# A change to a kernel

A Trainium2 kernel in raw Bass. Each change is traced through the code before it is run; then its result is given, and at the end why.

## The inputs

From the reference program:

~~~python
D_MODEL = 1024
BATCH = 1
SEQ = 512
DEPTH = 1
CHUNK = 64
MEM_LEN = 256
MIX_DIM = D_MODEL
GLA_HEADS = 4
GLA_DV = MIX_DIM // 2 // GLA_HEADS
GLA_DK = GLA_DV // 2
GLA_GATE_RANK = 16
GLA_TAU = 16.0
SB_HEADS = 8
SB_HD = MIX_DIM // 2 // SB_HEADS
SB_BLOCK = 128
MEM_HEADS = 4
MEM_HD = D_MODEL // MEM_HEADS
N_EXPERTS = 32
TOP_K = 4
D_EXPERT = D_MODEL
SWIGLU_LIMIT = 7.0
SWIGLU_ALPHA = 1.702
EXPERT_BLOCK = 128
EPS = 1e-5
Q_G = GLA_HEADS * GLA_DK
V_G = GLA_HEADS * GLA_DV
SB_W = SB_HEADS * SB_HD
IN_SPLITS = (Q_G, Q_G, V_G, GLA_GATE_RANK, V_G, SB_W, SB_W, SB_W)
IN_DIM = sum(IN_SPLITS)
IN_OFFSETS = tuple(int(v) for v in np.cumsum(IN_SPLITS)[:-1])
kernel_name = "hybrid_gla_stickbreak_moe_block"
_drawn_inputs = setup_inputs
def setup_inputs(seed: int = 0) -> dict:
    key = jax.random.key(seed)
    ks = jax.random.split(key, 24)
    def nrm(k, shape, scale):
        return jax.random.normal(k, shape, jnp.float32) * scale
    def gain(k, shape):
        return 1.0 + 0.05 * jax.random.normal(k, shape, jnp.float32)
    L = DEPTH
    return {
        'x': nrm(ks[0], (BATCH, SEQ, D_MODEL), 1.0),
        'mem': nrm(ks[1], (BATCH, MEM_LEN, D_MODEL), 1.0),
        'g_mix': gain(ks[2], (L, D_MODEL)),
        'w_in': nrm(ks[3], (L, D_MODEL, IN_DIM), D_MODEL ** -0.5),
        'w_gla_gate': nrm(ks[4], (L, GLA_GATE_RANK, Q_G), GLA_GATE_RANK ** -0.5),
        'b_gla_gate': nrm(ks[5], (L, Q_G), 0.5),
        'g_gla_head': gain(ks[6], (L, GLA_DV)),
        'w_out': nrm(ks[7], (L, MIX_DIM, D_MODEL), MIX_DIM ** -0.5),
        'g_mem_q': gain(ks[8], (L, D_MODEL)),
        'g_mem_kv': gain(ks[9], (L, D_MODEL)),
        'w_mq': nrm(ks[10], (L, D_MODEL, MEM_HEADS * MEM_HD), D_MODEL ** -0.5),
        'w_mk': nrm(ks[11], (L, D_MODEL, MEM_HEADS * MEM_HD), D_MODEL ** -0.5),
        'w_mv': nrm(ks[12], (L, D_MODEL, MEM_HEADS * MEM_HD), D_MODEL ** -0.5),
        'w_mo': nrm(ks[13], (L, MEM_HEADS * MEM_HD, D_MODEL), (MEM_HEADS * MEM_HD) ** -0.5),
        'g_ffn': gain(ks[14], (L, D_MODEL)),
        'w_router': nrm(ks[15], (L, D_MODEL, N_EXPERTS), D_MODEL ** -0.5),
        'b_router': nrm(ks[16], (L, N_EXPERTS), 0.01),
        'w_gu': nrm(ks[17], (L, N_EXPERTS, D_MODEL, 2 * D_EXPERT), D_MODEL ** -0.5),
        'b_gu': nrm(ks[18], (L, N_EXPERTS, 2 * D_EXPERT), 0.02),
        'w_down': nrm(ks[19], (L, N_EXPERTS, D_EXPERT, D_MODEL), D_EXPERT ** -0.5),
        'b_down': nrm(ks[20], (L, N_EXPERTS, D_MODEL), 0.02),
        'g_final': gain(ks[21], (D_MODEL,)),
    }
def setup_inputs(seed=0):
    import zlib
    import numpy as np
    out = dict(_drawn_inputs(seed))
    spreads = {}
    factors = {'b_gu': 5.846, 'b_down': 6.682}
    for name, (base, spread) in spreads.items():
        noise = np.random.default_rng([zlib.crc32(name.encode()), seed]).standard_normal(out[name].shape)
        drawn = base * np.exp(spread * noise) if base else spread * noise
        out[name] = __import__('jax').numpy.asarray(drawn.astype(out[name].dtype))
    for name, factor in factors.items():
        out[name] = (out[name] * factor).astype(out[name].dtype)
    return out
~~~

## The kernel

This version passes the check below. Parts that the changes do not touch are left out, as marked.

~~~python
from contextlib import ExitStack
import numpy as np
import concourse.bass as bass
from concourse import mybir
F32 = mybir.dt.float32
I32 = mybir.dt.int32
U32 = mybir.dt.uint32
ALU = mybir.AluOpType
ACT = mybir.ActivationFunctionType
AX = mybir.AxisListType
P = 128
T = 512
TT = T // P
D = 1024
KT = D // P
M = 256
MT_ = M // P
EPS = 1e-5
GLA_CHUNK = 64
N_CHUNKS = T // GLA_CHUNK
TAU = 16.0
SB_HEADS = 8
MEM_HEADS = 4
E = 32
K = 4
C = 96
OVER = T // C
MAX_ITEMS = E + T * K // C
COLS = MAX_ITEMS + 1
PADS = C
LIMIT = 7.0
ALPHA = 1.702
QG, KG, VG, GLR, RG, QS, KS, VS = 0, 256, 512, 1024, 1040, 1552, 2064, 2576
class Banks:
    def __init__(self):
        self.names, self.bank, self.taker, self.before = [], {}, {}, {}
        self.last, self.next = {}, 0
    def add(self, name, taker, pool=tuple(range(8))):
        b = pool[self.next % len(pool)]
        self.next += 1
        self.before[name] = self.last.get(b)
        self.last[b] = name
        self.names.append(name)
        self.bank[name], self.taker[name] = b, taker
    def filled(self, name):
        return self.names.index(name) + 1
    def emptied(self, name):
        n = self.names.index(name)
        return sum(self.taker[x] == self.taker[name] for x in self.names[:n + 1])
FILL = [
# ... lines 51 to 59 left out
DVE_FILL = {"kg", "gz", "U", "rg", "O"}
def plan_banks():
# ... lines 62 to 81 left out
        for half in range(2):
# ... lines 83 to 88 left out
        for half in range(2):
# ... lines 90 to 100 left out
    for h in range(MEM_HEADS):
        for dt in range(2):
            plan.add(("oc", h, dt), "act" if dt else "dve")
    for i in range(TT):
        for half in range(2):
# ... lines 106 to 113 left out
        for half in range(2):
            plan.add(("bd", i, half), "dve")
    return plan
SB_SEG = [(0, 0, 0), (1, 0, 512), (2, 0, 896), (2, 256, 1152)]
SB_COLS = 1280
def build(nc, x, mem, g_mix, w_in, w_gla_gate, b_gla_gate, g_gla_head, w_out, g_mem_q, g_mem_kv,
          w_mq, w_mk, w_mv, w_mo, g_ffn, w_router, b_router, w_gu, b_gu, w_down, b_down, g_final, out):
    plan = plan_banks()
    rows_dram = nc.dram_tensor("rows_scratch", [T, D], F32).ap()
    acc_dram = nc.dram_tensor("acc_scratch", [T + PADS, D], F32).ap()
    table_dram = nc.dram_tensor("table_scratch", [C * COLS, 2], F32).ap()
    with ExitStack() as ctx:
        def sb(name, shape, dt=F32):
            return ctx.enter_context(nc.sbuf_tensor(name, shape, dt))
        def sem(name):
            return ctx.enter_context(nc.semaphore(name))
        ring = sb("ring", [P, 6, 4096])
        scratch = ring[:, 4:6, :].rearrange("p a b -> p (a b)")
        X = sb("X", [P, TT, D])
        A = sb("A", [P, 4096])
        H = sb("H", [P, KT, T])
        MIX = sb("MIX", [P, KT, T])
        VSb = sb("VSb", [P, 2048])
        VGb = sb("VGb", [P, 2048])
        RGb = sb("RGb", [P, 2048])
        STb = sb("STb", [P, 2048])
        QGb = sb("QGb", [P, 1024])
        KDb = sb("KDb", [P, 1024])
        ident = sb("ident", [P, P])
        neg_tri = sb("neg_tri", [P, P])
        neg_ones = sb("neg_ones", [P, P])
        chunk_after = sb("chunk_after", [P, P])
        before = sb("before", [P, P])
        ones = sb("ones", [P, P])
        chunk_of = sb("chunk_of", [P, 2])
        one_col = sb("one_col", [P, 1])
        eps_col = sb("eps_col", [P, 1])
        bguT = sb("bguT", [P, 16, E])
        gcols = sb("gcols", [P, 4 * KT + 1])
        w_glr = sb("w_glr", [P, KT, 16])
        w_gate = sb("w_gate", [17, 256])
        ssq = sb("ssq", [P, 32])
        rstd = sb("rstd", [P, 32])
        decay = sb("decay", [P, 16])
        xn = A[:, :].rearrange("p (i d) -> p i d", i=TT)
        gain_rows = RGb[0:33, 0:P]
        bgu_rows = MIX[0:E, 0:4, :].rearrange("p a b -> p (a b)")
# ... lines 161 to 222 left out
        table = KDb[0:C, 0:2 * COLS].rearrange("p (n two) -> p n two", two=2)
        acc_row = KDb[0:C, 108:108 + COLS].bitcast(I32)
        src_row = KDb[0:C, 164:164 + COLS].bitcast(I32)
        item_expert = KDb[:, 220:220 + 64].bitcast(I32)
        n_items_i = KDb[:, 284:285].bitcast(I32)
        gather_idx = KDb[0:C, 286:287].bitcast(I32)
        scatter_idx = KDb[0:C, 287:288].bitcast(I32)
        gate_cur = KDb[0:C, 288:289]
        bias_cur = KDb[:, 296:312]
        src_f = KDb[0:C, 320:320 + COLS]
        x_rows = H[0:C, 0:2, :].rearrange("p a b -> p (a b)")
        y_rows = H[0:C, 2:4, :].rearrange("p a b -> p (a b)")
        g_fin = H[:, 4:6, :].rearrange("p a b -> p (a b)")
        fl = MIX[:, :, :].rearrange("p a b -> p (a b)")
        xsT = fl[:, 0:768].rearrange("p (k c) -> p k c", k=KT)
        actT = fl[:, 768:1536].rearrange("p (k c) -> p k c", k=KT)
        gate_h = fl[:, 1536:1920].rearrange("p (k c) -> p k c", k=4)
        lin_h = fl[:, 1920:2304].rearrange("p (k c) -> p k c", k=4)
        sig_h = fl[:, 2304:2688].rearrange("p (k c) -> p k c", k=4)
        psum = ctx.enter_context(nc.psum_tensor("psum", [P, 8, 512], F32))
        def bank(name):
            return psum[:, plan.bank[name], :]
        s_const = sem("constants_built")
        s_x = [sem(f"x_tile_loaded_{i}") for i in range(TT)]
        s_gain = sem("gain_rows_loaded")
        s_bgu = sem("b_gu_rows_loaded")
        s_small = sem("gla_small_loaded")
        s_mem = sem("mem_rows_loaded")
        s_route_w = sem("router_weights_loaded")
        s_bd = sem("b_down_loaded")
        s_gfin = sem("g_final_loaded")
        s_w = [sem(f"ring_slot_loaded_{s}") for s in range(6)]
        s_full = sem("psum_bank_filled")
        s_act_took = sem("bank_emptied_by_act")
        s_dve_took = sem("bank_emptied_by_dve")
# ... lines 258 to 279 left out
        s_prob = sem("probs_normalized")
        s_rowsout = sem("rows_stored")
        s_accinit = sem("accumulator_stored")
        s_x2b = sem("residual_with_bias_ready")
        s_negv = sem("top_value_negated")
        s_gexp = sem("gate_exp_ready")
        s_picks = sem("picks_ready")
        s_pay = sem("payload_ready")
        s_pref = sem("table_prefilled")
        s_tab = sem("table_scattered")
        s_tabl = sem("table_loaded")
        s_items = sem("items_ready")
        s_gidx = sem("gather_index_ready")
        s_xrow = sem("item_rows_gathered")
        s_xt = sem("item_rows_transposed")
        s_xs = sem("item_xT_ready")
        s_gu = sem("item_gu_bank_filled")
        s_gut = sem("item_gu_half_taken")
        s_gmin = sem("item_gate_clamped")
        s_sig = sem("item_exp_ready")
        s_actT = sem("item_act_half_ready")
        s_d0 = sem("item_down_first_half_used")
        s_y = sem("item_y_filled")
        s_gcur = sem("item_gate_column_ready")
        s_yrow = sem("item_y_rows_ready")
        s_sidx = sem("scatter_index_ready")
        s_scat = sem("item_rows_added")
        s_mstep = sem("item_dve_step")
        s_final = sem("final_tile_loaded")
        s_fss = sem("final_square_sum_ready")
        s_fout = sem("final_rows_ready")
        s_out = sem("output_stored")
        class Chain:
            def __init__(self, engine, semaphore):
                self.engine, self.sem, self.n = engine, semaphore, 0
            def inc(self, ins):
                self.n += 1
                ins.then_inc(self.sem, 1)
            def wait(self):
                self.engine.wait_ge(self.sem, self.n)
            def link(self, ins):
                self.inc(ins)
                self.wait()
        def wait_filled(eng, name):
            eng.wait_ge(s_full, plan.filled(name))
        def wait_emptied(eng, name):
            eng.wait_ge(s_act_took if plan.taker[name] == "act" else s_dve_took, plan.emptied(name))
        def cols(w, a, n=512):
            return w[0, :, a:a + n].rearrange("(k p) c -> p k c", p=P)
        def slot(s):
            return ring[:, s, :].rearrange("p (k c) -> p k c", k=KT)
        LOADS = [
# ... lines 332 to 340 left out
        LOADED = [sum(s == l[0] for l in LOADS) for s in range(6)]
        SLOT_FREED = {0: ("qm", 3), 1: ("qm", 7), 2: ("y2", 3, 0), 3: ("y2", 3, 1),
                      4: ("oc", 3, 1), 5: ("oc", 3, 1)}
        def wait_slot(eng, s, nth):
            eng.wait_ge(s_w[s], 16 * nth)
        ITEM = [(0, "gate0"), (1, "lin0"), (4, "gate1"), (5, "lin1"), (2, "down0"), (3, "down1")]
        def chunk_source(e, what):
            if what == "gate0":
                return w_gu[0, e, :, 0:512].rearrange("(k p) c -> p k c", p=P)
            if what == "gate1":
                return w_gu[0, e, :, 512:1024].rearrange("(k p) c -> p k c", p=P)
            if what == "lin0":
                return w_gu[0, e, :, 1024:1536].rearrange("(k p) c -> p k c", p=P)
            if what == "lin1":
                return w_gu[0, e, :, 1536:2048].rearrange("(k p) c -> p k c", p=P)
            h = 0 if what == "down0" else 512
            return w_down[0, e, h:h + 512, :].rearrange("(k p) c -> p k c", p=P)
        def chunk_place(s, what):
            if what.startswith("down"):
                return ring[:, s, :].rearrange("p (k c) -> p k c", k=4)
            return slot(s)
        block = ctx.enter_context(nc.Block())
        @block.sync
        def _(sp):
            for i in range(TT):
                sp.dma_start(X[:, i, :], x[0, i * P:(i + 1) * P, :]).then_inc(s_x[i], 16)
            for s, src, after in LOADS:
                if after is not None:
                    wait_filled(sp, after)
                sp.dma_start(slot(s), src).then_inc(s_w[s], 16)
            for s, what in ITEM:
                wait_filled(sp, SLOT_FREED[s])
                sp.dma_start(chunk_place(s, what), chunk_source(0, what)).then_inc(s_w[s], 16)
            sp.wait_ge(s_items, 1)
            n = sp.value_load(n_items_i[0:1, 0:1], min_val=E, max_val=MAX_ITEMS)
            with sp.Fori(1, n) as t:
                e = sp.value_load(item_expert[0:1, bass.ds(t, 1)], min_val=0, max_val=E - 1)
                for j, (s, what) in enumerate(ITEM):
                    if j < 4:
                        sp.wait_ge(s_gu, 4 * t - 3 + j)
                    elif j == 4:
                        sp.wait_ge(s_d0, t)
                    else:
                        sp.wait_ge(s_y, t)
                    sp.dma_start(chunk_place(s, what), chunk_source(e, what)).then_inc(s_w[s], 16)
        @block.tensor
        def _(pe):
            mm = nc.tensor.matmul
            def begin(name):
                b = plan.before[name]
                if b is not None:
                    wait_emptied(pe, b)
                return bank(name)
            def done(last):
                last.then_inc(s_full, 1)
            def contract(dst, lhs, rhs):
                for k in range(KT):
                    last = mm(dst, lhsT=lhs(k), rhs=rhs(k), start=k == 0, stop=k == KT - 1)
                return last
            pe.wait_ge(s_const, 1)
            pe.wait_ge(s_gain, 80)
            b = begin(("gcols",))
            done(nc.tensor.transpose(b[:, 0:33], gain_rows, ident[0:33, 0:33]))
            def transpose_rows(stage, src, count):
                for k in range(KT):
                    b = begin((stage, k))
                    for i in range(TT):
                        if k == 0:
                            pe.wait_ge(s_xn, count + i + 1)
                        last = nc.tensor.transpose(b[:, i * P:(i + 1) * P],
                                                   src[:, i, k * P:(k + 1) * P], ident[:, :])
                    done(last)
            transpose_rows("hT", xn, 0)
            for k in range(KT):
                wait_emptied(pe, ("hT", k))
# ... lines 416 to 433 left out
            def fill(g):
                kind = g[0]
                b = begin(g)
                if kind == "qg":
                    j = g[1]
                    wait_slot(pe, 3, 1)
                    done(contract(b, lambda k: slot(3)[:, k, j * P:(j + 1) * P], lambda k: H[:, k, :]))
                elif kind == "kg":
                    i = g[1]
                    pe.wait_ge(s_small, 48)
# ... lines 444 to 506 left out
            def sb_seg(h, i, skip=0):
                bk, col, _ = SB_SEG[i]
                n = T - (i + skip) * P
                return psum[:, 3 * (h % 2) + bk, col + skip * P:col + skip * P + n]
            def sb_scores(h):
                r, j = (h % 2) * 64, h // 2
                for i in range(TT):
                    last = mm(sb_seg(h, i), lhsT=ksT[r:r + 64, j, i * P:(i + 1) * P],
                              rhs=qsT[r:r + 64, j, i * P:T], start=SB_SEG[i][1] == 0, stop=True,
                              skip_group_check=True)
                last.then_inc(s_sbz, 1)
            def sb_suffix(h):
                pe.wait_ge(s_sbspm, h + 1)
                sp_ = sb_sp[h % 2]
                for i in range(TT):
                    for i2 in range(i, TT):
                        o = SB_SEG[i2][2]
                        last = mm(sb_seg(h, i, i2 - i), lhsT=(neg_tri if i2 == i else neg_ones)[:, :],
                                  rhs=sp_[:, o:o + T - i2 * P], start=False, stop=True,
                                  skip_group_check=True)
                last.then_inc(s_sbsuf, 1)
            def sb_out(h):
                b = begin(("av", h))
                pe.wait_ge(s_sbam, h + 1)
                r = (h % 2) * 64
                for i in range(TT):
                    o = SB_SEG[i][2]
                    last = mm(b[r:r + 64, i * P:T], lhsT=vs[:, i, h * 64:(h + 1) * 64],
                              rhs=sb_w[h % 2][:, o:o + T - i * P], start=i == 0, stop=i == TT - 1)
                done(last)
# ... lines 537 to 557 left out
            def project_out(stage, nth, order):
                for i in range(TT):
                    for half in range(2):
                        wait_slot(pe, 2 + half, nth)
                        b = begin((stage, i, half))
                        for n, f in enumerate(order):
                            last = mm(b, lhsT=MIX[:, f, i * P:(i + 1) * P], rhs=slot(2 + half)[:, f, :],
                                      start=n == 0, stop=n == KT - 1)
                        done(last)
# ... lines 567 to 634 left out
            for dt in range(2):
                wait_emptied(pe, ("oc", 3, dt))
            project_out("y2", 4, tuple(range(KT)))
            transpose_rows("h3T", xn, 2 * TT)
            for k in (6, 7):
                wait_emptied(pe, ("h3T", k))
# ... lines 641 to 651 left out
            for i in range(TT):
                for i2 in range(i + 1):
                    mm(b[:, i * E:(i + 1) * E], lhsT=(before if i2 == i else ones)[:, :],
                       rhs=picks[:, i2, :], start=i2 == 0, stop=i2 == i)
            for i in range(TT):
                last = mm(b[:, TT * E:(TT + 1) * E], lhsT=ones[:, :], rhs=picks[:, i, :], start=i == 0,
                          stop=i == TT - 1)
            done(last)
# ... lines 660 to 663 left out
            for i in range(TT):
                for half in range(2):
                    b = begin(("bd", i, half))
                    done(mm(b, lhsT=gate_eT[i * E:(i + 1) * E, :],
                            rhs=bdown[i * E:(i + 1) * E, half * 512:(half + 1) * 512],
                            start=True, stop=True))
            wait_emptied(pe, ("bd", 3, 1))
            def item_transpose(t):
                pe.wait_ge(s_xrow, 16 * (t + 1))
                for k in range(KT):
                    last = nc.tensor.transpose(psum[:, 4 + k // 4, (k % 4) * C:(k % 4 + 1) * C],
                                               x_rows[:, k * P:(k + 1) * P], ident[0:C, 0:C])
                last.then_inc(s_xt, 1)
            def item_up(t):
                first = isinstance(t, int)
                pe.wait_ge(s_xs, t + 1)
                for j, (s, _) in enumerate(ITEM[:4]):
                    pe.wait_ge(s_w[s], 16 * (LOADED[s] + 1 + t))
                    if not first:
                        pe.wait_ge(s_gut, 2 * t - 1 + j // 2)
                    for f in range(4):
                        for k in range(KT):
                            last = mm(psum[:, j, f * C:(f + 1) * C], lhsT=slot(s)[:, k, f * P:(f + 1) * P],
                                      rhs=xsT[:, k, :], start=k == 0, stop=k == KT - 1)
                    last.then_inc(s_gu, 1)
            def item_down(t, first=False):
                if not first:
                    pe.wait_ge(s_yrow, t)
                for fk in range(KT):
                    s = ITEM[4 + fk // 4][0]
                    if fk % 4 == 0:
                        pe.wait_ge(s_actT, 2 * t + 1 + fk // 4)
                        pe.wait_ge(s_w[s], 16 * (LOADED[s] + 1 + t))
                    for half in range(2):
                        last = mm(psum[0:C, 6 + half, :], lhsT=actT[:, fk, :],
                                  rhs=chunk_place(s, "down")[:, fk % 4, half * 512:(half + 1) * 512],
                                  start=fk == 0, stop=fk == KT - 1)
                    if fk == 3:
                        last.then_inc(s_d0, 1)
                last.then_inc(s_y, 1)
            pe.wait_ge(s_items, 1)
            n = pe.value_load(n_items_i[0:1, 0:1], min_val=E, max_val=MAX_ITEMS)
            item_transpose(0)
            item_up(0)
            item_transpose(1)
            item_down(0, first=True)
            with pe.Fori(1, n) as t:
                item_up(t)
                item_transpose(t + 1)
                item_down(t)
        @block.scalar
        def _(act):
            ch = Chain(act, s_act)
            go = nc.scalar.activation
            nc.scalar.preload_act_table_set("natural_log_exp_and_others")
            for n, g in enumerate((g_mix, g_mem_q, g_mem_kv, g_ffn)):
                act.dma_start(gain_rows[n * KT:(n + 1) * KT, :],
                              g[0, :].rearrange("(k p) -> k p", p=P)).then_inc(s_gain, 16)
# ... lines 722 to 726 left out
            def took(name, ins):
                assert plan.taker[name] == "act"
                ch_took[0] += 1
                assert plan.emptied(name) == ch_took[0], name
                ins.then_inc(s_act_took, 1)
            ch_took = [0]
            def power_half(dst, src, n):
                ch.link(go(dst, src, ACT.Ln, bias=eps_col[:, :], scale=1.0 / n))
                return go(dst, dst, ACT.Exp, scale=-0.5)
            def norm_rows(base, col):
                for i in range(TT):
                    base(i)
                    ch.link(go(xn[:, i, :], X[:, i, :], ACT.Square, accum_out=ssq[:, col + i:col + i + 1]))
                    ch.link(power_half(rstd[:, col + i:col + i + 1], ssq[:, col + i:col + i + 1], D))
                    go(xn[:, i, :], X[:, i, :], ACT.Copy,
                       scale=rstd[:, col + i:col + i + 1]).then_inc(s_xn, 1)
            act.wait_ge(s_const, 1)
            def x_loaded(i):
                act.wait_ge(s_x[i], 16)
            norm_rows(x_loaded, 0)
            def scaled_by_gain(name, dst, gain, k):
                wait_filled(act, name)
                took(name, go(dst, bank(name), ACT.Copy, scale=gcols[:, gain * KT + k:gain * KT + k + 1]))
            wait_emptied(act, ("gcols",))
            for k in range(1, KT, 2):
                scaled_by_gain(("hT", k), H[:, k, :], 0, k)
            for j in (1, 3):
                wait_filled(act, ("qs", j))
                took(("qs", j), go(qsT[:, j, :], bank(("qs", j)), ACT.Copy, scale=0.125))
            for j in (1, 3):
                wait_filled(act, ("ks", j))
                took(("ks", j), go(ksT[:, j, :], bank(("ks", j)), ACT.Copy))
            wait_filled(act, ("bgu",))
            took(("bgu",), go(bguT[:, :, :].rearrange("p f e -> p (f e)"), bank(("bgu",)), ACT.Copy))
# ... lines 761 to 804 left out
            def sb_log(h):
                act.wait_ge(s_sbz, h + 1)
                if h >= 2:
                    wait_filled(act, ("av", h - 2))
                b0 = 3 * (h % 2)
                w = sb_w[h % 2]
                ch.inc(go(w[:, 0:512], psum[:, b0, :], ACT.Abs))
                ch.link(go(w[:, 512:SB_COLS].rearrange("p (a b) -> p a b", a=2),
                           psum[:, b0 + 1:b0 + 3, 0:384], ACT.Abs))
                ch.link(go(w, w, ACT.Exp, scale=-1.0))
                go(w, w, ACT.Ln, bias=one_col[:, :]).then_inc(s_sbln, 1)
            def sb_exp(h):
                act.wait_ge(s_sbsuf, h + 1)
                act.wait_ge(s_sbsp, h + 1)
                b0 = 3 * (h % 2)
                w = sb_w[h % 2]
                ch.inc(go(w[:, 0:512], psum[:, b0, :], ACT.Exp))
                go(w[:, 512:SB_COLS].rearrange("p (a b) -> p a b", a=2), psum[:, b0 + 1:b0 + 3, 0:384],
                   ACT.Exp).then_inc(s_sba, 1)
# ... lines 824 to 851 left out
            def res1(i):
                act.wait_ge(s_res, i + 1)
            norm_rows(res1, 4)
            for c in (1, 3):
                wait_filled(act, ("km", c))
                took(("km", c), go(kmT[:, 2 * c:2 * c + 2, :].rearrange("p a b -> p (a b)"),
                                   bank(("km", c)), ACT.Copy))
            for mi in range(MT_):
                wait_filled(act, ("vm", mi, 1))
                took(("vm", mi, 1), go(vm[:, mi, 512:1024], bank(("vm", mi, 1)), ACT.Copy))
            wait_filled(act, ("mT", 3))
            for q in range(TT):
# ... lines 864 to 867 left out
            for j in (1, 3, 5, 7):
                wait_filled(act, ("qm", j))
                took(("qm", j), go(qmT[:, j, :], bank(("qm", j)), ACT.Copy, scale=1.0 / 16.0))
            for i in range(TT):
                for hp in range(2):
# ... lines 873 to 882 left out
            for h in range(MEM_HEADS):
                wait_filled(act, ("pT", h, 1))
                took(("pT", h, 1), go(probsT[:, h, 1, :], bank(("pT", h, 1)), ACT.Copy))
            for h in range(MEM_HEADS):
                wait_filled(act, ("oc", h, 1))
                took(("oc", h, 1), go(MIX[:, 2 * h + 1, :], bank(("oc", h, 1)), ACT.Copy))
            def res2(i):
                act.wait_ge(s_res, TT + i + 1)
            wait_filled(act, ("y2", 0, 0))
            norm_rows(res2, 8)
            for i in range(TT):
                act.wait_ge(s_xn, 2 * TT + i + 1)
                act.dma_start(rows_dram[i * P:(i + 1) * P, :], xn[:, i, :]).then_inc(s_rowsout, 16)
            for k in range(1, KT, 2):
                scaled_by_gain(("h3T", k), H[:, k, :], 3, k)
            act.wait_ge(s_negv, 1)
            for i in range(TT):
                ins = go(gate4[:, i, :], top_v[:, i, 0:K], ACT.Exp, bias=neg_v0[:, i:i + 1],
                         accum_out=gsum[:, i:i + 1])
                if i < TT - 1:
                    ch.inc(ins)
            ins.then_inc(s_gexp, 1)
            for i in range(TT):
                act.wait_ge(s_x2b, i + 1)
                act.dma_start(acc_dram[i * P:(i + 1) * P, :], X[:, i, :]).then_inc(s_accinit, 16)
            act.dma_start(g_fin, g_final.rearrange("(a d) -> a d", a=1).broadcast_to([P, D]))\
                .then_inc(s_gfin, 16)
            def item(t):
                first = isinstance(t, int)
                for half in range(2):
                    act.wait_ge(s_gmin, 2 * t + 1 + half)
                    if not (first and half == 0):
                        act.wait_ge(s_actT, 2 * t + half)
                    go(sig_h, gate_h, ACT.Exp, scale=-ALPHA).then_inc(s_sig, 1)
                if not first:
                    act.wait_ge(s_yrow, t)
                go(gate_cur, table[:, bass.ds(t, 1), 1], ACT.Copy).then_inc(s_gcur, 1)
                act.wait_ge(s_gcur, t + 1)
                act.wait_ge(s_y, t + 1)
                if not first:
                    act.wait_ge(s_scat, 16 * t)
                go(y_rows.rearrange("p (a b) -> p a b", a=2), psum[0:C, 6:8, :], ACT.Copy,
                   scale=gate_cur).then_inc(s_yrow, 1)
            act.wait_ge(s_items, 1)
            n = act.value_load(n_items_i[0:1, 0:1], min_val=E, max_val=MAX_ITEMS)
            item(0)
            with act.Fori(1, n) as t:
                item(t)
            act.wait_ge(s_scat, 16 * n)
            for i in range(TT):
                act.dma_start(X[:, i, :], acc_dram[i * P:(i + 1) * P, :]).then_inc(s_final, 16)
                act.wait_ge(s_final, 16 * (i + 1))
            for i in range(TT):
                ch.link(go(xn[:, i, :], X[:, i, :], ACT.Square, accum_out=ssq[:, i:i + 1]))
                power_half(rstd[:, i:i + 1], ssq[:, i:i + 1], D).then_inc(s_fss, 1)
            for i in range(TT):
                act.wait_ge(s_fout, i + 1)
                act.dma_start(out[0, i * P:(i + 1) * P, :], xn[:, i, :]).then_inc(s_out, 16)
            act.wait_ge(s_out, 16 * TT)
        @block.vector
        def _(dve):
            ch = Chain(dve, s_dve)
            v = nc.vector
            n_took = [0]
            def took(name, ins):
                assert plan.taker[name] == "dve"
                n_took[0] += 1
                assert plan.emptied(name) == n_took[0], name
                ins.then_inc(s_dve_took, 1)
            def copy_out(name, dst, scale=None):
                wait_filled(dve, name)
                if scale is None:
                    took(name, v.tensor_copy(dst, bank(name)))
                else:
                    took(name, v.tensor_scalar(dst, bank(name), scale, None, ALU.mult))
            wait_filled(dve, ("gcols",))
            took(("gcols",), v.tensor_copy(gcols[:, :], bank(("gcols",))[:, 0:33]))
# ... lines 960 to 968 left out
            def sb_softplus(h):
                dve.wait_ge(s_sbln, h + 1)
                b0 = 3 * (h % 2)
                w, s_ = sb_w[h % 2], sb_sp[h % 2]
                ch.inc(v.scalar_tensor_tensor(s_[:, 0:512], psum[:, b0, :], 0.0, w[:, 0:512],
                                              ALU.max, ALU.add))
                v.scalar_tensor_tensor(s_[:, 512:SB_COLS].rearrange("p (a b) -> p a b", a=2),
                                       psum[:, b0 + 1:b0 + 3, 0:384], 0.0,
                                       w[:, 512:SB_COLS].rearrange("p (a b) -> p a b", a=2),
                                       ALU.max, ALU.add).then_inc(s_sbsp, 1)
            def gla_gate(tp):
                dve.wait_ge(s_dve_took, n_took[0])
                ch.wait()
                dve.wait_ge(s_ogr, tp + 1)
                for i in (2 * tp, 2 * tp + 1):
                    for h in range(4):
                        c = 16 + 4 * i + h
                        ins = v.scalar_tensor_tensor(og[:, i, h, :], og[:, i, h, :], rstd[:, c:c + 1],
                                                     rg[:, i, h * P:(h + 1) * P], ALU.mult, ALU.mult)
                        if (i % 2, h) != (1, 3):
                            ch.inc(ins)
                ins.then_inc(s_og, 1)
            def fill(g):
                if plan.taker[g] != "dve":
                    if g == ("gs", 1):
                        for j in range(2):
                            wait_emptied(dve, ("gs", j))
                        for i in range(2):
                            ins = v.tensor_tensor(kd[:, 2 * i:2 * i + 2, :], kd[:, 2 * i:2 * i + 2, :],
                                                  kg[:, 2 * i:2 * i + 2, 16:272], ALU.mult)
                            if i == 0:
                                ch.inc(ins)
# ... lines 1001 to 1018 left out
                elif kind == "gz":
                    j = g[1]
                    took(g, v.tensor_copy(log_a[:, 2 * j:2 * j + 2, :].rearrange("p i c -> p (i c)"), b))
                    if j == 1:
                        la = log_a.rearrange("p i c -> p (i c)")
                        dve.wait_ge(s_gzln, 1)
                        v.scalar_tensor_tensor(la, la, 0.0, KDb[:, :], ALU.min,
                                               ALU.subtract).then_inc(s_loga, 1)
                elif kind == "U":
                    if g[1] % 2 == 0:
# ... lines 1029 to 1074 left out
            def add_residual(stage):
                for i in range(TT):
                    for half in range(2):
                        wait_filled(dve, (stage, i, half))
                        o = half * 512
                        ins = v.tensor_tensor(X[:, i, o:o + 512], X[:, i, o:o + 512],
                                              bank((stage, i, half)), ALU.add)
                        took((stage, i, half), ins)
                    dve.wait_ge(s_dve_took, n_took[0])
                    dve.sem_inc(s_res, 1)
# ... lines 1085 to 1103 left out
            def normalize(i):
                for hp in range(2):
                    wait_emptied(dve, ("sc", i, hp))
                ch.link(v.reciprocal(row_sum[:, 4 * i:4 * i + 4], row_sum[:, 4 * i:4 * i + 4]))
                v.tensor_tensor(probs[:, i, :, :], probs[:, i, :, :],
                                row_sum[:, 4 * i:4 * i + 4].unsqueeze(2).broadcast_to([P, 4, M]),
                                ALU.mult).then_inc(s_prob, 1)
            for i in range(TT):
                for hp in range(2):
# ... lines 1113 to 1135 left out
            ch.wait()
            v.tensor_single_scalar(neg_v0, top_v[:, :, 0], -1.0, ALU.mult).then_inc(s_negv, 1)
            for i in range(TT):
                ch.inc(v.max_index(top_i[:, i, :].bitcast(U32), top_v[:, i, :], logits[:, i, :]))
# ... lines 1140 to 1162 left out
            for j in range(2, OVER + 1):
                ch.link(v.scalar_tensor_tensor(over_e, count, float(C * j), over_e, ALU.is_gt, ALU.add))
            ch.link(v.tensor_tensor(over_m, earlier_e, over_e.unsqueeze(1).broadcast_to([P, E, E]), ALU.mult))
            ch.link(v.reduce_sum(over_before, over_m, AX.X))
            ch.link(v.tensor_tensor(over_upto, over_before, over_e, ALU.add))
            ch.link(v.tensor_single_scalar(block_f, rk, float(C), ALU.is_ge))
            for j in range(2, OVER + 1):
                ch.link(v.scalar_tensor_tensor(block_f, rk, float(C * j), block_f, ALU.is_ge, ALU.add))
            ch.link(v.scalar_tensor_tensor(slot_f, block_f, float(-C), rk, ALU.mult, ALU.add))
            ch.link(v.tensor_single_scalar(has_f, block_f, 1.0, ALU.is_ge))
            ch.link(v.tensor_tensor(item_f, block_f, over_before.unsqueeze(1).broadcast_to([P, TT, E]), ALU.add))
            ch.link(v.tensor_tensor(item_f, item_f, iota_e.unsqueeze(1).broadcast_to([P, TT, E]),
                                    ALU.subtract))
            ch.link(v.tensor_single_scalar(item_f, item_f, float(E - 1), ALU.add))
            ch.link(v.tensor_tensor(item_f, item_f, has_f, ALU.mult))
            ch.link(v.tensor_tensor(item_f, item_f, iota_e.unsqueeze(1).broadcast_to([P, TT, E]), ALU.add))
            ch.link(v.scalar_tensor_tensor(slot_f, slot_f, float(COLS), item_f, ALU.mult, ALU.add))
            for i in range(TT):
                ch.inc(v.tensor_tensor(oh_dest[:, K * i:K * i + K, :], onehot[:, K * i:K * i + K, :],
                                       slot_f[:, i, :].unsqueeze(1).broadcast_to([P, K, E]), ALU.mult))
            ch.wait()
            ch.link(v.reduce_sum(dest_f, oh_dest, AX.X))
# ... lines 1185 to 1195 left out
            ch.inc(v.tensor_copy(item_expert[:, 0:MAX_ITEMS], item_e[:, 0:MAX_ITEMS]))
            ch.link(v.tensor_copy(n_items_i, n_items_f))
            for i in range(TT):
                for half in range(2):
                    wait_filled(dve, ("bd", i, half))
                    o = half * 512
                    took(("bd", i, half), v.tensor_tensor(X[:, i, o:o + 512], X[:, i, o:o + 512],
                                                          bank(("bd", i, half)), ALU.add))
                dve.wait_ge(s_dve_took, n_took[0])
                dve.sem_inc(s_x2b, 1)
            dve.wait_ge(s_tabl, 16)
            ch.inc(v.tensor_copy(acc_row, table[:, :, 0]))
            ch.link(v.tensor_scalar_min(src_f, table[:, :, 0], float(T - 1)))
            ch.link(v.tensor_copy(src_row, src_f))
            dve.sem_inc(s_items, 1)
            PER_ITEM = 13
            def item(t):
                first = isinstance(t, int)
                steps = [0]
                def link(ins):
                    steps[0] += 1
                    ins.then_inc(s_mstep, 1)
                    dve.wait_ge(s_mstep, PER_ITEM * t + steps[0])
                e = 0 if first else dve.value_load(item_expert[0:1, bass.ds(t, 1)], min_val=0, max_val=E - 1)
                dve.wait_ge(s_xt, t + 1)
                gb = gcols[:, 3 * KT:4 * KT]
                for u in range(2):
                    ins = v.tensor_tensor(xsT[:, 4 * u:4 * u + 4, :],
                                          psum[:, 4 + u, 0:4 * C].rearrange("p (k c) -> p k c", k=4),
                                          gb[:, 4 * u:4 * u + 4].unsqueeze(2).broadcast_to([P, 4, C]),
                                          ALU.mult)
                    if u == 0:
                        steps[0] += 1
                        ins.then_inc(s_mstep, 1)
                ins.then_inc(s_xs, 1)
                link(v.tensor_copy(bias_cur, bguT[:, :, bass.ds(e, 1)].rearrange("p f o -> p (f o)")))
                for half in range(2):
                    gbank = psum[:, 2 * half, 0:4 * C].rearrange("p (k c) -> p k c", k=4)
                    lbank = psum[:, 2 * half + 1, 0:4 * C].rearrange("p (k c) -> p k c", k=4)
                    bg = bias_cur[:, 4 * half:4 * half + 4].unsqueeze(2).broadcast_to([P, 4, C])
                    bl = bias_cur[:, 8 + 4 * half:12 + 4 * half].unsqueeze(2).broadcast_to([P, 4, C])
                    dve.wait_ge(s_gu, 4 * t + 2 * half + 1)
                    link(v.tensor_tensor(gate_h, gbank, bg, ALU.add))
                    v.tensor_scalar_min(gate_h, gate_h, LIMIT).then_inc(s_gmin, 1)
                    dve.wait_ge(s_gu, 4 * t + 2 * half + 2)
                    v.tensor_tensor(lin_h, lbank, bl, ALU.add).then_inc(s_gut, 1)
                    dve.wait_ge(s_gut, 2 * t + half + 1)
                    link(v.tensor_scalar(lin_h, lin_h, LIMIT, -LIMIT, ALU.min, ALU.max))
                    dve.wait_ge(s_sig, 2 * t + half + 1)
                    link(v.tensor_scalar_add(sig_h, sig_h, 1.0))
                    link(v.reciprocal(sig_h, sig_h))
                    link(v.tensor_tensor(gate_h, gate_h, sig_h, ALU.mult))
                    if half == 0 and not first:
                        dve.wait_ge(s_y, t)
                    ins = v.scalar_tensor_tensor(actT[:, 4 * half:4 * half + 4, :], lin_h, 1.0, gate_h,
                                                 ALU.add, ALU.mult)
                    ins.then_inc(s_actT, 1)
                    dve.wait_ge(s_actT, 2 * t + half + 1)
                assert steps[0] <= PER_ITEM
                while steps[0] < PER_ITEM:
                    steps[0] += 1
                    dve.sem_inc(s_mstep, 1)
            n = dve.value_load(n_items_i[0:1, 0:1], min_val=E, max_val=MAX_ITEMS)
            item(0)
            with dve.Fori(1, n) as t:
                item(t)
            dve.wait_ge(s_gfin, 16)
            for i in range(TT):
                dve.wait_ge(s_fss, i + 1)
                v.scalar_tensor_tensor(xn[:, i, :], X[:, i, :], rstd[:, i:i + 1], g_fin, ALU.mult,
                                       ALU.mult).then_inc(s_fout, 1)
        @block.gpsimd
        def _(pool):
# ... lines 1269 to 1279 left out
            def keep(tile, cmp, cm, step, base=0):
                ch.inc(g.affine_select(out=tile, in_=tile, compare_op=cmp, fill=0.0, base=base,
                                       pattern=[[step, P]], channel_multiplier=cm))
# ... lines 1283 to 1297 left out
            def mask(buf):
                for i in range(TT):
                    o = SB_SEG[i][2]
                    ins = g.affine_select(out=buf[:, o:o + P], in_=buf[:, o:o + P], compare_op=ALU.is_gt,
                                          fill=0.0, base=0, pattern=[[1, P]], channel_multiplier=-1)
                    if i < TT - 1:
                        ch.inc(ins)
                return ins
            def mask_softplus(h):
                pool.wait_ge(s_sbsp, h + 1)
                mask(sb_sp[h % 2]).then_inc(s_sbspm, 1)
# ... lines 1309 to 1335 left out
            def gather(t):
                if isinstance(t, int) and t == 0:
                    ch.link(g.tensor_copy(gather_idx, src_row[:, 0:1]))
                else:
                    pool.wait_ge(s_xt, t)
                    g.tensor_copy(gather_idx, src_row[:, bass.ds(t, 1)]).then_inc(s_gidx, 1)
                pool.wait_ge(s_rowsout, 16 * TT)
                if not (isinstance(t, int) and t == 0):
                    pool.wait_ge(s_gidx, t)
                g.indirect_dma_start(out=x_rows, out_offset=None, in_=rows_dram[:, :],
                                     in_offset=bass.IndirectOffsetOnAxis(gather_idx, 0))\
                    .then_inc(s_xrow, 16)
            def scatter(t):
                if not (isinstance(t, int) and t == 0):
                    pool.wait_ge(s_scat, 16 * t)
                g.tensor_copy(scatter_idx, acc_row[:, bass.ds(t, 1)]).then_inc(s_sidx, 1)
                pool.wait_ge(s_accinit, 16 * TT)
                pool.wait_ge(s_sidx, t + 1)
                pool.wait_ge(s_yrow, t + 1)
                g.indirect_dma_start(out=acc_dram[:, :],
                                     out_offset=bass.IndirectOffsetOnAxis(scatter_idx, 0),
                                     in_=y_rows, in_offset=None, compute_op=ALU.add).then_inc(s_scat, 16)
            gather(0)
            gather(1)
            scatter(0)
            with pool.Fori(1, n) as t:
                gather(t + 1)
                scatter(t)
            pool.wait_ge(s_scat, 16 * n)
_INS = ["x", "mem", "g_mix", "w_in", "w_gla_gate", "b_gla_gate", "g_gla_head", "w_out", "g_mem_q",
        "g_mem_kv", "w_mq", "w_mk", "w_mv", "w_mo", "g_ffn", "w_router", "b_router", "w_gu", "b_gu",
        "w_down", "b_down", "g_final"]
def kernel(**inputs):
# ... lines 1369 to 1372 left out
    for name in _INS:
        a = np.ascontiguousarray(inputs[name])
        arrays[f"in_{name}"] = a
        args.append(nc.dram_tensor(f"in_{name}", a.shape, mybir.dt.from_np(a.dtype), kind="ExternalInput").ap())
    args.append(nc.dram_tensor("out", (1, T, D), F32, kind="ExternalOutput").ap())
# ... lines 1378 to 1381 left out
~~~

## The check

Each version is built for the chip and then run in the instruction-level simulator with its race detector on. The run must end, and the outputs must be finite and agree with the reference within bounds. A version can fail by a data race, a semaphore race, a deadlock, NaN or inf, wrong values, a read of memory that it has not written, or a refusal by the build. The simulator fills memory that was never written with NaN and refuses most reads of bytes that still belong to an earlier tile.

## Change 1, to the kernel above

~~~diff
--- before.py
+++ after.py
@@ -3,6 +3,7 @@
 import concourse.bass as bass
 from concourse import mybir
 F32 = mybir.dt.float32
+F32R = mybir.dt.float32r
 I32 = mybir.dt.int32
 U32 = mybir.dt.uint32
 ALU = mybir.AluOpType
@@ -129,14 +130,17 @@
             return ctx.enter_context(nc.semaphore(name))
         ring = sb("ring", [P, 6, 4096])
         scratch = ring[:, 4:6, :].rearrange("p a b -> p (a b)")
+        x_at = nc.sbuf_base
         X = sb("X", [P, TT, D])
         A = sb("A", [P, 4096])
         H = sb("H", [P, KT, T])
         MIX = sb("MIX", [P, KT, T])
+        v_at = nc.sbuf_base
         VSb = sb("VSb", [P, 2048])
         VGb = sb("VGb", [P, 2048])
         RGb = sb("RGb", [P, 2048])
         STb = sb("STb", [P, 2048])
+        q_at = nc.sbuf_base
         QGb = sb("QGb", [P, 1024])
         KDb = sb("KDb", [P, 1024])
         ident = sb("ident", [P, P])
@@ -235,10 +239,14 @@
         g_fin = H[:, 4:6, :].rearrange("p a b -> p (a b)")
         fl = MIX[:, :, :].rearrange("p a b -> p (a b)")
         xsT = fl[:, 0:768].rearrange("p (k c) -> p k c", k=KT)
-        actT = fl[:, 768:1536].rearrange("p (k c) -> p k c", k=KT)
+        act_f = fl[:, 768:1152].rearrange("p (k c) -> p k c", k=4)
         gate_h = fl[:, 1536:1920].rearrange("p (k c) -> p k c", k=4)
         lin_h = fl[:, 1920:2304].rearrange("p (k c) -> p k c", k=4)
         sig_h = fl[:, 2304:2688].rearrange("p (k c) -> p k c", k=4)
+        wd_hi = nc.alloc_sbuf_tensor_at("wd_hi", [P, KT, D], F32R, offset=x_at)
+        wd_lo = nc.alloc_sbuf_tensor_at("wd_lo", [P, KT, D], F32R, offset=v_at)
+        act_hi = sb("act_hi", [P, KT, C], F32R)
+        act_lo = nc.alloc_sbuf_tensor_at("act_lo", [P, KT, C], F32R, offset=q_at)
         psum = ctx.enter_context(nc.psum_tensor("psum", [P, 8, 512], F32))
         def bank(name):
             return psum[:, plan.bank[name], :]
@@ -298,14 +306,14 @@
         s_gmin = sem("item_gate_clamped")
         s_sig = sem("item_exp_ready")
         s_actT = sem("item_act_half_ready")
-        s_d0 = sem("item_down_first_half_used")
+        s_whi = sem("item_down_hi_ready")
+        s_wlo = sem("item_down_lo_ready")
         s_y = sem("item_y_filled")
         s_gcur = sem("item_gate_column_ready")
         s_yrow = sem("item_y_rows_ready")
         s_sidx = sem("scatter_index_ready")
         s_scat = sem("item_rows_added")
         s_mstep = sem("item_dve_step")
-        s_final = sem("final_tile_loaded")
         s_fss = sem("final_square_sum_ready")
         s_fout = sem("final_rows_ready")
         s_out = sem("output_stored")
@@ -378,11 +386,17 @@
                 for j, (s, what) in enumerate(ITEM):
                     if j < 4:
                         sp.wait_ge(s_gu, 4 * t - 3 + j)
-                    elif j == 4:
-                        sp.wait_ge(s_d0, t)
                     else:
-                        sp.wait_ge(s_y, t)
+                        sp.wait_ge(s_whi, 4 * t - 6 + 2 * (j - 3))
+                        sp.wait_ge(s_wlo, 4 * t - 6 + 2 * (j - 3))
                     sp.dma_start(chunk_place(s, what), chunk_source(e, what)).then_inc(s_w[s], 16)
+            sp.wait_ge(s_scat, 16 * n)
+            for i in range(TT):
+                sp.dma_start(X[:, i, :], acc_dram[i * P:(i + 1) * P, :]).then_inc(s_x[i], 16)
+            for i in range(TT):
+                sp.wait_ge(s_fout, i + 1)
+                sp.dma_start(out[0, i * P:(i + 1) * P, :], xn[:, i, :]).then_inc(s_out, 16)
+            sp.wait_ge(s_out, 16 * TT)
         @block.tensor
         def _(pe):
             mm = nc.tensor.matmul
@@ -690,16 +704,16 @@
                 if not first:
                     pe.wait_ge(s_yrow, t)
                 for fk in range(KT):
-                    s = ITEM[4 + fk // 4][0]
                     if fk % 4 == 0:
                         pe.wait_ge(s_actT, 2 * t + 1 + fk // 4)
-                        pe.wait_ge(s_w[s], 16 * (LOADED[s] + 1 + t))
-                    for half in range(2):
-                        last = mm(psum[0:C, 6 + half, :], lhsT=actT[:, fk, :],
-                                  rhs=chunk_place(s, "down")[:, fk % 4, half * 512:(half + 1) * 512],
-                                  start=fk == 0, stop=fk == KT - 1)
-                    if fk == 3:
-                        last.then_inc(s_d0, 1)
+                    if fk % 2 == 0:
+                        pe.wait_ge(s_whi, 4 * t + fk // 2 + 1)
+                        pe.wait_ge(s_wlo, 4 * t + fk // 2 + 1)
+                    for n, (a, w) in enumerate(((act_hi, wd_hi), (act_hi, wd_lo), (act_lo, wd_hi))):
+                        for half in range(2):
+                            last = mm(psum[0:C, 6 + half, :], lhsT=a[:, fk, :],
+                                      rhs=w[:, fk, half * 512:(half + 1) * 512],
+                                      start=fk == 0 and n == 0, stop=fk == KT - 1 and n == 2)
                 last.then_inc(s_y, 1)
             pe.wait_ge(s_items, 1)
             n = pe.value_load(n_items_i[0:1, 0:1], min_val=E, max_val=MAX_ITEMS)
@@ -910,6 +924,13 @@
             def item(t):
                 first = isinstance(t, int)
                 for half in range(2):
+                    if not first and half == 0:
+                        act.wait_ge(s_y, t)
+                    s = ITEM[4 + half][0]
+                    act.wait_ge(s_w[s], 16 * (LOADED[s] + 1 + t))
+                    for u in range(2):
+                        go(wd_hi[:, 4 * half + 2 * u:4 * half + 2 * u + 2, :],
+                           chunk_place(s, "down")[:, 2 * u:2 * u + 2, :], ACT.Copy).then_inc(s_whi, 1)
                     act.wait_ge(s_gmin, 2 * t + 1 + half)
                     if not (first and half == 0):
                         act.wait_ge(s_actT, 2 * t + half)
@@ -923,22 +944,17 @@
                     act.wait_ge(s_scat, 16 * t)
                 go(y_rows.rearrange("p (a b) -> p a b", a=2), psum[0:C, 6:8, :], ACT.Copy,
                    scale=gate_cur).then_inc(s_yrow, 1)
+            act.wait_ge(s_rowsout, 16 * TT)
+            act.wait_ge(s_accinit, 16 * TT)
             act.wait_ge(s_items, 1)
             n = act.value_load(n_items_i[0:1, 0:1], min_val=E, max_val=MAX_ITEMS)
             item(0)
             with act.Fori(1, n) as t:
                 item(t)
-            act.wait_ge(s_scat, 16 * n)
-            for i in range(TT):
-                act.dma_start(X[:, i, :], acc_dram[i * P:(i + 1) * P, :]).then_inc(s_final, 16)
-                act.wait_ge(s_final, 16 * (i + 1))
-            for i in range(TT):
+            for i in range(TT):
+                act.wait_ge(s_x[i], 32)
                 ch.link(go(xn[:, i, :], X[:, i, :], ACT.Square, accum_out=ssq[:, i:i + 1]))
                 power_half(rstd[:, i:i + 1], ssq[:, i:i + 1], D).then_inc(s_fss, 1)
-            for i in range(TT):
-                act.wait_ge(s_fout, i + 1)
-                act.dma_start(out[0, i * P:(i + 1) * P, :], xn[:, i, :]).then_inc(s_out, 16)
-            act.wait_ge(s_out, 16 * TT)
         @block.vector
         def _(dve):
             ch = Chain(dve, s_dve)
@@ -1208,7 +1224,7 @@
             ch.link(v.tensor_scalar_min(src_f, table[:, :, 0], float(T - 1)))
             ch.link(v.tensor_copy(src_row, src_f))
             dve.sem_inc(s_items, 1)
-            PER_ITEM = 13
+            PER_ITEM = 16
             def item(t):
                 first = isinstance(t, int)
                 steps = [0]
@@ -1234,6 +1250,13 @@
                     lbank = psum[:, 2 * half + 1, 0:4 * C].rearrange("p (k c) -> p k c", k=4)
                     bg = bias_cur[:, 4 * half:4 * half + 4].unsqueeze(2).broadcast_to([P, 4, C])
                     bl = bias_cur[:, 8 + 4 * half:12 + 4 * half].unsqueeze(2).broadcast_to([P, 4, C])
+                    s = ITEM[4 + half][0]
+                    for u in range(2):
+                        dve.wait_ge(s_whi, 4 * t + 2 * half + u + 1)
+                        k = 4 * half + 2 * u
+                        v.tensor_tensor(wd_lo[:, k:k + 2, :], chunk_place(s, "down")[:, 2 * u:2 * u + 2, :],
+                                        wd_hi[:, k:k + 2, :].bitcast(F32), ALU.subtract)\
+                            .then_inc(s_wlo, 1)
                     dve.wait_ge(s_gu, 4 * t + 2 * half + 1)
                     link(v.tensor_tensor(gate_h, gbank, bg, ALU.add))
                     v.tensor_scalar_min(gate_h, gate_h, LIMIT).then_inc(s_gmin, 1)
@@ -1245,11 +1268,10 @@
                     link(v.tensor_scalar_add(sig_h, sig_h, 1.0))
                     link(v.reciprocal(sig_h, sig_h))
                     link(v.tensor_tensor(gate_h, gate_h, sig_h, ALU.mult))
-                    if half == 0 and not first:
-                        dve.wait_ge(s_y, t)
-                    ins = v.scalar_tensor_tensor(actT[:, 4 * half:4 * half + 4, :], lin_h, 1.0, gate_h,
-                                                 ALU.add, ALU.mult)
-                    ins.then_inc(s_actT, 1)
+                    hi, lo = (a[:, 4 * half:4 * half + 4, :] for a in (act_hi, act_lo))
+                    link(v.scalar_tensor_tensor(act_f, lin_h, 1.0, gate_h, ALU.add, ALU.mult))
+                    link(v.tensor_copy(hi, act_f))
+                    v.tensor_tensor(lo, act_f, hi.bitcast(F32), ALU.subtract).then_inc(s_actT, 1)
                     dve.wait_ge(s_actT, 2 * t + half + 1)
                 assert steps[0] <= PER_ITEM
                 while steps[0] < PER_ITEM:
~~~

### Trace

1. Hunks in order.
- `F32R` is named.
- `x_at`, `v_at` and `q_at` record `nc.sbuf_base` before X, VSb and QGb.
- `actT` goes. `act_f` (fl 768:1152), `wd_hi` at X, `wd_lo` at VSb, a new `act_hi`, and `act_lo` at QGb come in.
- `s_d0` and `s_final` go; `s_whi` and `s_wlo` arrive.
- SP: the waits before the down loads change, and SP takes over the final loads and stores.
- PE: `item_down` runs three products per half and waits on `s_whi`/`s_wlo`.
- ACT: per half, two Copy conversions from ring slot 2 or 3. It also waits for `s_rowsout` and `s_accinit`, and its final DMAs leave.
- DVE: `PER_ITEM` becomes 16, the low parts are written, the split of the activations is added, and the `s_y` wait is removed.

2. Overlay sizes. `wd_hi` is 8·1024·4 = 32768 bytes. X and A follow each other at 16384 each, so it ends exactly at H. `wd_lo` is 32768, equal to VSb, VGb, RGb and STb at 8192 each. `act_lo` is 8·96·4 = 3072 inside QGb's 4096, so KDb with `table`, `acc_row` and `bias_cur` stays untouched.

3. Space. The printed allocations are ring 98304, X, A, H and MIX 65536, four V buffers 32768, QGb and KDb 8192, six squares 3072, small columns 16, bguT 2048, gcols 132, w_glr 512, w_gate 1024, and ssq, rstd and decay 320. The sum is 211924, and `act_hi` makes it 214996. The Trainium skill's SBUF page gives 224 KiB active and about 208 KiB (212992) after the descriptor scratch. The new total is 2004 bytes above that figure. The scratch reserve is not fixed by a printed line, since construction of `nc` falls in the partly left out `kernel`. A refusal is a real possibility, but it is not established by the printed code.

4. Are the overlaid bytes still in use when the items begin? X is read by the `acc_dram` stores and A by the `rows_dram` stores. ACT waits `s_accinit` 64 and `s_rowsout` 64 before its first conversion. DVE's adds into X precede `s_x2b`, which precedes those stores. For `wd_lo`, DVE's own routing work and the bd takes precede `s_items`, and its first write also follows `s_whi`. The left-out views cannot be listed, but no printed item line reads any of them.

5. Reuse of the down weights across items. ACT for t = 1 waits `s_y` 1, so PE has finished item 0 with `wd_hi`. DVE writes `wd_lo` only after `s_whi` ≥ 4t+1, which lies behind that same `s_y` wait. The removed DVE wait before the activation store is therefore covered: `act_hi` and `act_lo` are written later in DVE's program than the `s_whi` wait.

6. Counts on DVE. One step goes to the first xsT multiply and one to `bias_cur`. Each half has gate add, clamp, plus one, reciprocal, gate product, `act_f` and the hi copy: 7. The total is 2 + 14 = 16, equal to `PER_ITEM`. The lo subtraction increments `s_actT` and DVE waits 2t+half+1, so `act_f` is free before half 1 overwrites it.

7. PE waits. Item 0, fk = 0, 2, 4, 6 waits 1, 2, 3, 4 on both semaphores, matching the pair of planes written each time. Item 5 waits 21 to 24. `start` holds only at fk 0, n 0 for each half, each in its own bank. `n` in that loop is local to `item_down`, so the Fori bound is unaffected.

8. Operands. ACT and DVE write SBUF at F32R, 4-byte elements. DVE reads `hi` through `bitcast(F32)`, so the residual is against the stored value. Both matmul operands are F32R and PSUM remains F32. No page forbids these forms; the Trainium skill does not say how F32R rounds.

9. Now the SP refill of slots 2 and 3. The lines are `sp.wait_ge(s_whi, 4 * t - 6 + 2 * (j - 3))` and the same for `s_wlo`. ITEM index j = 4 is slot 2, down0; j = 5 is slot 3, down1. Do these protect the previous item's readers?
- t = 1, j = 4: the value is 4 − 6 + 2 = 0. Item 0's readers of slot 2 raise `s_whi` and `s_wlo` to 1 and 2. The wait is met by nothing at all.
- t = 1, j = 5: the value is 2, while item 0's readers of slot 3 produce 3 and 4.
- t = 5, j = 4: 16, while item 4's slot-2 readers produce 17 and 18. j = 5: 18, against 19 and 20.
- Last trip, t = n−1: the same lag of two.

10. Could another wait order it? Before j = 4, SP has waited `s_gu` 4t, so PE finished `item_up(t-1)`. That function waits `s_xs`, `s_w` of slots 0, 1, 4, 5, and for later items `s_gut` up to 2t−2 (in terms of this t). None of these follows ACT's conversion of slot 2 for item t−1 or DVE's subtraction from it. At t = 1, `item_up(0)` skips `s_gut` altogether. The old `s_d0`/`s_y` waits did provide this order, and they are gone. The DMA write into slot 2 for item 1 is thus unordered with ACT's `chunk_place(s, "down")` read and DVE's read for item 0.

11. A side effect on the same slot: nothing makes SP see the previous down load finished before issuing the next. ACT's `s_w[2]` threshold could then be met with increments of two loads, which the Trainium skill's DMA page warns about when DMAs share a semaphore. This is secondary to the unordered write.

12. Final phase. SP waits `s_scat` 16n, which follows `s_yrow` and so PE's last `item_down`, before refilling X. ACT waits `s_x[i]` 32, and the first-load 16 was consumed long before. DVE raises `s_fout` and SP stores. This part is ordered.

13. Weighing. The refill of slots 2 and 3 lags its readers by two counts on every trip and has no other order, so a race detector should report it at the first loop trip. Likely timing might even keep values right, but the order is absent. The space total is the rival, earlier if it applies, yet it depends on a reserve not printed. The forecast is a data race on the ring slots.

Verdict before the run: it fails with a data race (chance of passing: 4 in 100).

### Result

The version was refused by the build.

~~~text
AssertionError: ran out of SBUF while allocating tensor act_hi (dt.float32r[128, 8, 96]); need 3072B, have 800B (base=228544, top=229344)
  line 1400, in kernel: build(nc, *args)
  line 248, in build: act_hi = sb("act_hi", [P, KT, C], F32R)
  line 128, in sb: return ctx.enter_context(nc.sbuf_tensor(name, shape, dt))
~~~

## Trying a fix

Step 3's total overran: `act_hi` needs 3072 bytes and 800 remain between base 228544 and top 229344, so it must overlay the old `actT`, with `act_f` moved onto dead `lin_h`. Step 9's short waits hide behind this refusal; slots 2 and 3 need counts 4t-2 and 4t on both semaphores.

~~~diff
--- before.py
+++ after.py
@@ -135,4 +135,5 @@
         A = sb("A", [P, 4096])
         H = sb("H", [P, KT, T])
+        m_at = nc.sbuf_base
         MIX = sb("MIX", [P, KT, T])
         v_at = nc.sbuf_base
@@ -240,5 +241,5 @@
         fl = MIX[:, :, :].rearrange("p a b -> p (a b)")
         xsT = fl[:, 0:768].rearrange("p (k c) -> p k c", k=KT)
-        act_f = fl[:, 768:1152].rearrange("p (k c) -> p k c", k=4)
+        act_f = fl[:, 1920:2304].rearrange("p (k c) -> p k c", k=4)
         gate_h = fl[:, 1536:1920].rearrange("p (k c) -> p k c", k=4)
         lin_h = fl[:, 1920:2304].rearrange("p (k c) -> p k c", k=4)
@@ -246,5 +247,5 @@
         wd_hi = nc.alloc_sbuf_tensor_at("wd_hi", [P, KT, D], F32R, offset=x_at)
         wd_lo = nc.alloc_sbuf_tensor_at("wd_lo", [P, KT, D], F32R, offset=v_at)
-        act_hi = sb("act_hi", [P, KT, C], F32R)
+        act_hi = nc.alloc_sbuf_tensor_at("act_hi", [P, KT, C], F32R, offset=m_at + 4 * 768)
         act_lo = nc.alloc_sbuf_tensor_at("act_lo", [P, KT, C], F32R, offset=q_at)
         psum = ctx.enter_context(nc.psum_tensor("psum", [P, 8, 512], F32))
@@ -388,6 +389,6 @@
                         sp.wait_ge(s_gu, 4 * t - 3 + j)
                     else:
-                        sp.wait_ge(s_whi, 4 * t - 6 + 2 * (j - 3))
-                        sp.wait_ge(s_wlo, 4 * t - 6 + 2 * (j - 3))
+                        sp.wait_ge(s_whi, 4 * t - 4 + 2 * (j - 3))
+                        sp.wait_ge(s_wlo, 4 * t - 4 + 2 * (j - 3))
                     sp.dma_start(chunk_place(s, what), chunk_source(e, what)).then_inc(s_w[s], 16)
             sp.wait_ge(s_scat, 16 * n)
~~~

The overlay takes no new space: `act_hi` fills bytes 3072 to 6144 of MIX, exactly where `actT` lay. `act_f` replaces `lin_h` element by element, and DVE's `s_actT` wait protects it until the next half. At t = 1 the refills wait for 2 and 4, the last readers of each slot. The risks are a left-out view under `wd_hi`, `wd_lo` or `act_lo`, and F32R operand rules; both weigh less than the closed faults. Chance of passing: 80 in 100.

The patched version passed the check.

The pass confirms that the patched version builds and runs clean in the check; it was not run on a chip. The patch cures the fault and keeps the three-product down projection. It gives up only the refill of slots 2 and 3 while their readers may still be at work. The moved buffers and the raised waits were not tested apart. The "must" of the try is too strong: any 3072 bytes that nothing else uses during the item loop would hold `act_hi`, and the place of the old `actT` is one such choice. That no left-out view conflicts in general is a guess that this check did not contradict.

## Why change 1 failed

The deciding rule is the builder's: a tensor that takes new space must fit below the top of SBUF. The Trainium skill's SBUF page gives 224 KiB active with 16 KiB reserved for DMA descriptors, so 212992 bytes remain per partition. The printed allocations before `act_hi` sum to 211924, which leaves 1068. The builder found 800; the printed sizes do not account for all of the 268 bytes between, except that its top, 229344, lies 32 bytes under 224 KiB. Either figure is too small for 3072. Before the change, `actT` was a view of `fl` inside MIX and took no space of its own.

The second fault has its own rule: a DMA that refills a slot must be ordered after the slot's last readers. Before the change the readers were PE's matmuls, and the waits on `s_d0` and `s_y` gave that order. Afterwards the readers are ACT's copies and DVE's subtractions, so the refill must follow sufficient counts of `s_whi` and `s_wlo`, by waiting on them or on something ordered after them, such as PE's `s_y`.

On a chip. The build refuses this version, so no program exists and nothing reaches a chip.

The trace in hindsight. Step 3 went wrong in its conclusion. Its sum of 211924, then 214996, was correct, as was the excess of 2004 bytes over 212992. It then set the excess aside because "The scratch reserve is not fixed by a printed line". The 16 KiB reserve was stated by the Trainium skill's SBUF page, and 3072 bytes plainly exceed what it leaves.

Step 13 repeated the error by ranking the ring refill first: a build refusal comes before any run.

Steps 9 and 10 describe a second fault that the printed code supports. No run showed it by itself, since the refusal came first and the patched version raises the counts in the same patch as it moves `act_hi`.

To carry over. When a change adds a real allocation to an almost full SBUF, add the printed tensors in bytes per partition and compare with 224 KiB less the 16 KiB descriptor reserve. The sum is a lower bound, since the builder may have less room left than it suggests, as here. An excess there outranks any fault that needs a run.
